# A change to a kernel

A Trainium2 kernel in raw Bass. Each change is traced through the code before it is run; then its result is given, and at the end why.

## The inputs

From the reference program:

~~~python
D_MODEL = 2048
BATCH = 1
SEQ = 256
DEPTH = 1
CHUNK = 64
EPS = 1e-5
HEAD_DIM = 64
N_HEADS = 32
N_KV = 8
GQ = N_HEADS // N_KV
WINDOW = 128
WIN_CHUNKS = WINDOW // CHUNK
Q_DIM = N_HEADS * HEAD_DIM
KV_DIM = N_KV * HEAD_DIM
SSD_EXPAND = 2
D_INNER = SSD_EXPAND * D_MODEL
SSD_HEAD_DIM = 64
SSD_HEADS = D_INNER // SSD_HEAD_DIM
SSD_GROUPS = 8
D_STATE = 128
CONV_K = 4
CONV_DIM = D_INNER + 2 * SSD_GROUPS * D_STATE
SSD_CHUNK = CHUNK
D_FF = 4 * D_MODEL
N_BRANCH = 2
SPLIT_SIZES = (Q_DIM, KV_DIM, KV_DIM, D_INNER, CONV_DIM, SSD_HEADS, N_BRANCH * D_MODEL)
SPLIT_IDX = tuple(int(i) for i in np.cumsum(SPLIT_SIZES)[:-1])
D_IN_PROJ = int(sum(SPLIT_SIZES))
kernel_name = "hybrid_swa_sink_alibi_ssd_gated_merge"
_drawn_inputs = setup_inputs
def setup_inputs(seed: int = 0) -> dict:
    key = jax.random.key(seed)
    ks = jax.random.split(key, 20)
    f32 = jnp.float32
    nrm = lambda k, shape, s: jax.random.normal(k, shape, f32) * s
    dt0 = jnp.exp(jax.random.uniform(ks[8], (SSD_HEADS,), f32) * (math.log(0.1) - math.log(0.001)) + math.log(0.001))
    return {
        "x": nrm(ks[0], (BATCH, SEQ, D_MODEL), 1.0),
        "norm1_w": 1.0 + nrm(ks[1], (D_MODEL,), 0.02),
        "w_in": nrm(ks[2], (D_MODEL, D_IN_PROJ), D_MODEL ** -0.5),
        "gate_bias": nrm(ks[3], (N_BRANCH * D_MODEL,), 0.02),
        "attn_sinks": nrm(ks[4], (N_HEADS,), 1.0),
        "w_o_attn": nrm(ks[5], (Q_DIM, D_MODEL), Q_DIM ** -0.5),
        "conv_w": nrm(ks[6], (CONV_K, CONV_DIM), CONV_K ** -0.5),
        "conv_b": nrm(ks[7], (CONV_DIM,), 0.02),
        "dt_bias": dt0 + jnp.log(-jnp.expm1(-dt0)),
        "a_log": jnp.log(jax.random.uniform(ks[9], (SSD_HEADS,), f32, 1.0, 16.0)),
        "d_skip": 1.0 + nrm(ks[10], (SSD_HEADS,), 0.02),
        "ssd_norm_w": 1.0 + nrm(ks[11], (D_INNER,), 0.02),
        "w_o_ssd": nrm(ks[12], (D_INNER, D_MODEL), D_INNER ** -0.5),
        "w_out": nrm(ks[13], (D_MODEL, D_MODEL), D_MODEL ** -0.5),
        "norm2_w": 1.0 + nrm(ks[14], (D_MODEL,), 0.02),
        "w_up": nrm(ks[15], (D_MODEL, D_FF), D_MODEL ** -0.5),
        "w_down": nrm(ks[16], (D_FF, D_MODEL), D_FF ** -0.5),
        "norm_final_w": 1.0 + nrm(ks[17], (D_MODEL,), 0.02),
    }
def setup_inputs(seed=0):
    import zlib
    import numpy as np
    out = dict(_drawn_inputs(seed))
    spreads = {}
    factors = {'norm1_w': 3.313,
     'gate_bias': 8.0,
     'attn_sinks': 29.536,
     'conv_b': 3.928,
     'd_skip': 200.0,
     'ssd_norm_w': 16.241,
     'norm2_w': 10.053,
     'norm_final_w': 22.412}
    for name, (base, spread) in spreads.items():
        noise = np.random.default_rng([zlib.crc32(name.encode()), seed]).standard_normal(out[name].shape)
        drawn = base * np.exp(spread * noise) if base else spread * noise
        out[name] = __import__('jax').numpy.asarray(drawn.astype(out[name].dtype))
    for name, factor in factors.items():
        out[name] = (out[name] * factor).astype(out[name].dtype)
    return out
~~~

## The kernel

This version passes the check below. Parts that the changes do not touch are left out, as marked.

~~~python
from contextlib import ExitStack
import concourse.bass as bass
from concourse import mybir
F32 = mybir.dt.float32
F32R = mybir.dt.float32r
ALU = mybir.AluOpType
ACT = mybir.ActivationFunctionType
AX = mybir.AxisListType.X
P = 128
T = 256
TT = T // P
D = 2048
KD = D // P
# ... lines 14 to 18 left out
D_INNER = 2 * D
# ... lines 20 to 25 left out
D_FF = 4 * D
# ... lines 27 to 36 left out
D_IN = G0 + 2 * D
PT_BANKS = (0, 1, 3)
RING = 4
SLAB = 1024
# ... lines 41 to 76 left out
def slot_round(phase, i, x):
    return PLAN[phase]["slab0"] // RING + i * (PLAN[phase]["slabs"] // RING) + x // RING
# ... lines 79 to 92 left out
def hybrid_block(nc, x, w_in, w_o_attn, w_o_ssd, w_out, w_up, w_down, sinks, dt_bias, a_log, d_skip, norm_final_w,
                 channel_table, shape_table, out):
    with ExitStack() as ctx:
# ... lines 96 to 100 left out
        raw = sb("raw", [P, RING, SLAB])
        w_hi = sb("w_hi", [P, RING, SLAB], F32R)
        w_lo = sb("w_lo", [P, RING, SLAB], F32R)
# ... lines 104 to 106 left out
        ga = sb("ga", [P, 4096])
# ... lines 108 to 119 left out
        small = sb("small", [P, 32])
# ... lines 121 to 127 left out
        x_sb = xg[:, :].rearrange("p (t n) -> p t n", t=TT)
        gs = xg[:, :].rearrange("p (f n) -> p f n", f=KD)
        ga_f = ga[:, :].rearrange("p (f n) -> p f n", f=KD)
# ... lines 131 to 136 left out
        sm = scr[:, 4480:4544]
        mx, mm_, negm, es, rsum, den, rden = [sm[:, 8 * n:8 * n + 8] for n in range(7)]
        dt_tmp = scr[:, 4544:4544 + 5 * 128]
        p1 = xg[:, 0:1024].rearrange("p (g k) -> p g k", g=GQ)
        pt = xg[:, 1024:2560].rearrange("p (b n) -> p b n", b=3)
        upad = scr[:, 0:1560].rearrange("p (f n) -> p f n", f=6)
        cv = scr[:, 1560:3096].rearrange("p (f n) -> p f n", f=6)
        th = scr[:, 3096:4632].rearrange("p (f n) -> p f n", f=6)
        prev = scr[:, 3096:4632].rearrange("p (c n) -> p c n", c=3)
        btok = scr[:, 4632:4888].rearrange("p (t n) -> p t n", t=TT)
        mt = scr[:, 4888:5912].rearrange("p (t n) -> p t n", t=TT)
        cbm = scr[:, 5912:6040].rearrange("p (t l) -> p t l", t=TT)
        rs = xg[:, 0:1024].rearrange("p (t n) -> p t n", t=TT)
        sz = rs
        yb = xg[:, 1024:2048].rearrange("p (t n) -> p t n", t=TT)
        xdt = xg[:, 2048:3072].rearrange("p (t n) -> p t n", t=TT)
        xd = xg[:, 3072:4096].rearrange("p (t n) -> p t n", t=TT)
        xdec = scr[:, 1560:2584].rearrange("p (t n) -> p t n", t=TT)
        tu = scr[:, 0:1024].rearrange("p (b n) -> p b n", b=2)
        rrow = scr[:, 1024:1280]
        diag = scr[:, 1280:1536].rearrange("p (t n) -> p t n", t=TT)
        junk = scr[:, 2048:4096]
# ... lines 159 to 165 stand in the diff
            gate_ready ya_ready
            pad_zero conv_bc conv_xa conv_xb th_bc th_x silu_bc silu_x rs_ready cb_done bt_done seg_out seg_min
            seg_exp btok_ready cbm_ready mt_ready xt_tr xs_used xdec_ready st_done prev1 prev2 prev3 prev_tmp yd0_done yd1_done
            y_part tz_ready sz_ready yo_done y_ready ssq_g std_g rstd_g yn_ready yt_done y_hi y_lo y_tmp
            m_sum2 m_hi m_lo
            sq2_ready x2t_done h2_hi h2_lo ssq2_sum std2 rstd2 diag_ready rr_done rr_ready
            u_hi u_sq u_lo sq3_ready sq3_dve x3_w ssq3_sum std3 rstd3 out_act out_dve""".split()
        S = {n: sem(n) for n in names}
        raw_landed = [sem(f"raw_landed{s}") for s in range(RING)]
        bank_free = [sem(f"bank_free{b}") for b in range(4)]
        class Chain:
            def __init__(self, eng, s):
                self.eng, self.s, self.base, self.n = eng, s, 0, 0
            def at(self, start):
                self.base, self.n = start, 0
            def link(self, ins):
                self.n += 1
                ins.then_inc(self.s, 1)
                self.eng.wait_ge(self.s, self.base + self.n)
        def width_of(n):
            narrow = isinstance(n, int) and DT_SLAB <= n + RING < DT_SLAB + 4
            return 4 * SSD_HEADS if narrow else SLAB
        def raw_count(slot, phase, i, x):
            return (slot_round(phase, i, x) + 2) * 16
        block = ctx.enter_context(nc.Block())
        def feature_src(w, row_tile, col, width=256, kt=4):
            v = w.rearrange("(k p) n -> p k n", p=P)
            return v[:, row_tile:row_tile + kt, bass.ds(col, width)]
# ... lines 194 to 200 stand in the diff
                if not (isinstance(n, int) and n < RING):
                    sp.wait_ge(S["lo_ready"], n - RING + 1)
                dst = raw[:, slot, :] if dst is None else dst
                sp.dma_start(dst, src).then_inc(raw_landed[slot], 16)
            def feature_job(phase, i, x0, w, col, rows=KD):
                for s in range(rows // 4):
                    load(phase, i, x0 + s, feature_src(w, 4 * s, col),
                         raw[:, (x0 + s) % RING, :].rearrange("p (k n) -> p k n", k=4))
            def token_job(phase, i, x0, w, col, rows=KD, row0=0):
                for s in range(rows // 2):
                    load(phase, i, x0 + s, feature_src(w, row0 + 2 * s, col, 512, 2),
                         raw[:, (x0 + s) % RING, :].rearrange("p (k n) -> p k n", k=2))
            def bc_job(phase, i, x0, g):
                for s in range(4):
                    load(phase, i, x0 + s, feature_src(w_in, 8 * (s % 2), g * STATE + (B0 if s < 2 else C0), STATE, 8),
                         raw[:, (x0 + s) % RING, :].rearrange("p (k n) -> p k n", k=8))
            feature_job("kv", 0, 0, w_in, K0)
            feature_job("kv", 0, 4, w_in, K0 + 256)
            token_job("kv", 0, 8, w_in, V0)
            for s in range(4):
                load("kv", 0, 16 + s, feature_src(w_in, 4 * s, DT0, SSD_HEADS),
                     raw[:, s, 0:4 * SSD_HEADS].rearrange("p (k n) -> p k n", k=4))
            loop(sp, "q", lambda i: feature_job("q", i, 0, w_in, i * 256 + Q0))
            def gate(phase, col):
# ... lines 225 to 227 left out
                loop(sp, phase, body)
            def rows_out(phase, w, rows, col=0):
                def body(i):
                    for k in range(2):
                        feature_job(phase, i, (rows // 4) * k, w, i * 512 + (col + 256 * k), rows)
                loop(sp, phase, body)
            gate("gate_a", G0)
            rows_out("attn_out", w_o_attn, KD)
            bc_job("first_group", 0, 0, 0)
            feature_job("first_group", 0, 4, w_in, X0)
            def group(phase, g, i, last=False):
                feature_job(phase, i, 0, w_in, g * GW + (X0 + 256))
                token_job(phase, i, 4, w_in, g * GW + Z0)
                if not last:
                    bc_job(phase, i, 12, g + 1)
                    feature_job(phase, i, 16, w_in, g * GW + (X0 + GW))
            loop(sp, "group", lambda i: group("group", i, i))
            group("last_group", GROUPS - 1, 0, last=True)
            gate("gate_s", G0 + D)
            rows_out("ssd_out", w_o_ssd, 2 * KD)
            for n in range(4):
                token_job("out", 0, 8 * n, w_out, 512 * n)
                if n == 0:
                    sp.wait_ge(S["m_sum2"], 8)
                    for t in range(TT):
                        sp.dma_start(x_sb[:, t, :], x[0, t * P:(t + 1) * P, :]).then_inc(S["x_loaded" if t == 0 else "x_again"], 16)
                    sp.wait_ge(S["m_lo"], 8)
                    sp.dma_start(wf, norm_final_w.partition_broadcast(P)).then_inc(S["wf_loaded"], 16)
            def down(phase, i, half, nb0):
                for k in range(2):
                    token_job(phase, i, 16 * k, w_down, i * 1024 + (512 * k + 512 * nb0), 2 * KD, half * 2 * KD)
            for half, name in enumerate("ab"):
                for part in range(2):
                    rows_out(f"up_{name}{part}", w_up, KD, half * (D_FF // 2) + part * D)
                if half == 0:
                    loop(sp, "down_a", lambda i: down("down_a", i, 0, 0))
                else:
                    down("down_b", 0, 1, 0)
                    down("down_end", 0, 1, 2)
            for n in range(4):
                for t, name in ((0, "out_act"), (1, "out_dve")):
                    cols = slice(n * 512, (n + 1) * 512)
                    sp.wait_ge(S[name], n + 1)
                    sp.dma_start(out[0, t * P:(t + 1) * P, cols], x_sb[:, t, cols]).then_inc(S["stored"], 16)
            sp.wait_ge(S["stored"], 8 * 16)
        @block.tensor
        def _(pe):
            mm = nc.tensor.matmul
            def split3(out_ap, a_hi, a_lo, b_hi, b_lo, start, stop):
# ... lines 277 to 283 left out
            def feature_job(phase, i, job, acts, side=None, bc=False, before=None):
# ... lines 285 to 287 left out
                for s in range(n):
                    slot = (x0 + s) % RING
                    if before:
                        before(s)
                    pe.wait_ge(S["lo_ready"], slab_no(phase, i, x0 + s) + 1)
                    for c in range(8):
                        col, f, k = (c, s // 2, 8 * (s % 2) + c) if bc else (2 * (c % 4) + c // 4, c // 4, 4 * s + c % 4)
                        w = slice(128 * col, 128 * col + 128)
                        a = acts(k)
                        last = split3(ps[bank][:, f * T:(f + 1) * T], w_hi[:, slot, w], w_lo[:, slot, w],
# ... lines 298 to 302 left out
            def token_job(phase, i, job, acts, side=None, narrow=False, before=None):
# ... lines 304 to 308 left out
                for s in range(n):
                    slot = (x0 + s) % RING
                    if before:
                        before(s)
                    pe.wait_ge(S["lo_ready"], slab_no(phase, i, x0 + s) + 1)
                    for k in range(kts):
                        c = slice(width * k, width * (k + 1))
                        a = acts(kts * s + k)
                        for t in range(TT):
                            last = split3(ps[banks[t]][:, 0:width], a[:, t * P:(t + 1) * P],
                                          a[:, T + t * P:T + (t + 1) * P], w_hi[:, slot, c], w_lo[:, slot, c],
# ... lines 320 to 325 left out
            def x_t(r):
                pe.wait_ge(S["xn_act"], r // 2 + 1)
                pe.wait_ge(S["xn_dve"], r // 2 + 1)
                if r >= 4:
                    pe.wait_ge(S["h_lo"], 2 * (r - 4) + 2)
                for k in range(2):
                    for t in range(TT):
                        last = nc.tensor.transpose(ps[4 + r % 4][:, (2 * k + t) * P:(2 * k + t + 1) * P],
                                                   x_sb[:, t, (2 * r + k) * P:(2 * r + k + 1) * P], ident)
                last.then_inc(S["xt_done"], 1)
            pe.wait_ge(S["tables_loaded"], 32)
# ... lines 337 to 342 left out
            feature_job("kv", 0, 0, h, rest_of_x, before=lambda s: pe.wait_ge(S["h_lo"], 4 * s + 4))
# ... lines 344 to 346 left out
            def scores(j):
# ... lines 348 to 350 left out
                for g, t in order:
                    half = slice(64 * (g % 2), 64 * (g % 2) + 64)
# ... lines 353 to 371 left out
            def values(j):
# ... lines 373 to 377 left out
                for g in range(GQ):
                    half = slice(64 * (g % 2), 64 * (g % 2) + 64)
# ... lines 380 to 395 left out
            def cumsums():
# ... lines 397 to 400 left out
                for c in (0, 2, 1, 3):
                    rows = slice(64 * (c % 2), 64 * (c % 2) + 64)
# ... lines 403 to 435 left out
            def ssd(g, x):
                known0 = isinstance(g, int) and g == 0
                if x == 1:
# ... lines 439 to 446 left out
                    for c in range(N_CHUNKS):
                        rows = slice(64 * (c % 2), 64 * (c % 2) + 64)
                        tok = slice(c * CHUNK, (c + 1) * CHUNK)
# ... lines 450 to 461 left out
                if x == 9:
# ... lines 463 to 466 left out
                    for c in range(3):
                        rows = slice(64 * (c % 2), 64 * (c % 2) + 64)
# ... lines 469 to 471 left out
                if x == 13:
                    pe.wait_ge(S["prev3"], g + 1)
                    for c in range(1, N_CHUNKS):
                        rows = slice(64 * (c % 2), 64 * (c % 2) + 64)
# ... lines 476 to 486 left out
            def y_diag(t):
                for c in (2 * t, 2 * t + 1):
                    rows = slice(64 * (c % 2), 64 * (c % 2) + 64)
                    for r in range(HPG):
                        cols = slice(64 * r, 64 * r + 64)
                        last = mm(ps[7 if t == 0 else 4][rows, cols], mt[rows, t, cols], xdt[rows, t, cols],
# ... lines 493 to 510 left out
            def x2_t(nb):
                for b in PLAN["out"]["jobs"][nb][1]:
                    pe.wait_ge(bank_free[b], bank_use("out", 0, nb, b) + 1)
                for q in range(2):
# ... lines 515 to 517 left out
                    for k in range(2):
                        for t in range(TT):
                            last = nc.tensor.transpose(ps[4 + r % 4][:, (2 * k + t) * P:(2 * k + t + 1) * P],
                                                       x_sb[:, t, (2 * r + k) * P:(2 * r + k + 1) * P], ident)
# ... lines 522 to 546 left out
            loop(pe, "down_a", down("down_a", 16))
            loop(pe, "up_b0", two_jobs("up_b0", a32))
            loop(pe, "up_b1", two_jobs("up_b1", a32))
            down("down_b", 32)(0)
            down("down_end")(0)
        @block.scalar
        def _(act):
            activation = nc.scalar.activation
            def split(phase, i, x):
                n = slab_no(phase, i, x)
                if isinstance(n, int) and n + RING >= N_SLABS:
                    return
                slot = x % RING
                act.wait_ge(S["slab_used"], n + 1)
                act.wait_ge(raw_landed[slot], raw_count(slot, phase, i, x))
                w = width_of(n)
                activation(w_hi[:, slot, 0:w], raw[:, slot, 0:w], ACT.Copy).then_inc(S["hi_ready"], 1)
            act.dma_start(const[:, :], shape_table[:, 0:C_COLS]).then_inc(S["tables_loaded"], 16)
            act.dma_start(neg_all, shape_table[:, C_NEG:C_NEG + NEG_COLS]).then_inc(S["rows_loaded"], 16)
            act.dma_start(chan[:, :], channel_table).then_inc(S["tables_loaded"], 16)
            act.dma_start(sink_b[:, :], sinks.partition_broadcast(P)).then_inc(S["rows_loaded"], 16)
# ... lines 568 to 575 stand in the diff
            activation(small[:, 2:4], small[:, 0:2], ACT.Sqrt, scale=1.0 / D, bias=const[:, C_EPS:C_EPS + 1]) \
                .then_inc(S["std1_ready"], 1)
            act.wait_ge(S["rstd1_ready"], 1)
            for n in range(4):
# ... lines 580 to 588 stand in the diff
                               scale=chan[:, V_N1 + k:V_N1 + k + 1]).then_inc(S["h_hi"], 1)
            for x in range(20):
                if x == 15:
                    act.wait_ge(S["slab_used"], 16)
                    for t in range(TT):
                        activation(vs[:, t, :], ps[2 + t][:, :], ACT.Copy).then_inc(bank_free[2 + t], 1)
                if x == 19:
                    act.wait_ge(S["rows_loaded"], 80)
                    activation(dt_tmp[:, 64:128], dt_tmp[:, 64:128], ACT.Exp).then_inc(S["neg_a"], 1)
                    act.wait_ge(S["dt_v"], 1)
                    activation(dt_tmp[:, 256:384], dt_tmp[:, 256:384], ACT.Exp, scale=-1.0).then_inc(S["dt_e"], 1)
                split("kv", 0, x)
            def attention(i, x):
# ... lines 602 to 608 stand in the diff
                                       accum_out=rsum[:, g:g + 1])
                            activation(p1[:, g, :], p1[:, g, :], ACT.Exp, scale=0.125, bias=negm[:, 4 + g:5 + g],
                                       accum_out=rsum[:, 4 + g:5 + g])
                        activation(es, es, ACT.Exp).then_inc(S["exp_done"], 1)
                    if x == "probs":
                        act.wait_ge(S["pt_done"], j + 1)
                        activation(pt[:, 0, :], ps[PT_BANKS[0]][:, :], ACT.Copy)
                        activation(pt[:, 2, :], ps[PT_BANKS[2]][:, :], ACT.Copy).then_inc(S["pt_act"], 1)
                    if x == "values":
                        act.wait_ge(S["pv_done"], j + 1)
                        activation(act32[:, bass.ds(2 * j, 2), 0:T], ps[7][:, :].rearrange("p (f t) -> p f t", f=2),
                                   ACT.Copy).then_inc(S["attn_hi"], 1)
            def q_body(i):
                for x in range(4):
                    if x == 3:
                        attention(i, "probs")
                        act.wait_ge(S["slab_used"], slab_no("q", i, 3) + 1)
                        if not (isinstance(i, int) and i == 0):
                            act.wait_ge(S["scores_done"], i)
                        activation(qt[:, :, :], ps[2][:, :].rearrange("p (f t) -> p f t", f=2), ACT.Copy) \
                            .then_inc(bank_free[2], 1)
# ... lines 630 to 663 left out
            act.wait_ge(S["half_ready"], 1)
# ... lines 665 to 674 left out
            def conv_in(phase, i, x, bank, f0):
                act.wait_ge(S["slab_used"], slab_no(phase, i, x) + 1)
                activation(upad[:, f0:f0 + 2, 4:4 + T], ps[bank][:, :].rearrange("p (f t) -> p f t", f=2), ACT.Copy) \
# ... lines 678 to 688 left out
            def ssd(g, x, phase, i, last=False):
                if x == 1:
                    act.wait_ge(S["cb_done"], g + 1)
                    activation(btok[:, :, :], ps[6][:, P:P + T].rearrange("p (t n) -> p t n", t=TT), ACT.Copy) \
# ... lines 693 to 702 left out
                if x == 9:
                    act.wait_ge(S["st_done"], g + 1)
                    activation(prev[:, 0, :], ps[4][:, :], ACT.Copy).then_inc(S["prev1"], 1)
# ... lines 706 to 714 left out
                if x == 16:
                    for t in range(TT):
                        act.wait_ge(S["y_ready"], 2 * g + t + 1)
                        activation(xdt[:, t, :], yb[:, t, :], ACT.Square, accum_out=small[:, 4 + t:5 + t]) \
                            .then_inc(S["ssq_g"], 1)
                    act.wait_ge(S["ssq_g"], 2 * g + 2)
                    activation(small[:, 6:8], small[:, 4:6], ACT.Sqrt, scale=1.0 / GW, bias=const[:, C_EPS4:C_EPS4 + 1]) \
                        .then_inc(S["std_g"], 1)
                if x == 18:
                    act.wait_ge(S["rstd_g"], g + 1)
                    for t in range(TT):
                        activation(yb[:, t, :], yb[:, t, :], ACT.Copy, scale=small[:, 8 + t:9 + t]).then_inc(S["yn_ready"], 1)
                if x == 19:
# ... lines 728 to 730 left out
                    for f in range(4):
                        activation(act32[:, bass.ds(4 * g + f, 1), 0:T],
                                   ps[6 + f // 2][:, (f % 2) * T:(f % 2 + 1) * T].unsqueeze(1), ACT.Copy,
# ... lines 734 to 744 left out
            def ssd_out_body(i):
                for k in range(2):
                    for x in range(8 * k, 8 * k + 8):
                        if x == 8 * k + 7:
                            act.wait_ge(S["m_sum2"], 2 * i + (k + 1))
                            activation(act16[:, bass.ds(4 * i + 2 * k, 2), 0:T], ga_f[:, bass.ds(4 * i + 2 * k, 2), :],
                                       ACT.Copy, scale=0.5).then_inc(S["m_hi"], 1)
                        split("ssd_out", i, x)
            loop(act, "ssd_out", ssd_out_body)
            def x2_side(nb):
                for q in range(2):
                    r = 2 * nb + q
                    act.wait_ge(S["x2t_done"], r + 1)
                    for k in (2 * r, 2 * r + 1):
                        activation(act32[:, k, 0:T], ps[4 + r % 4][:, (k % 2) * T:(k % 2 + 1) * T], ACT.Copy,
                                   scale=chan[:, V_N2 + k:V_N2 + k + 1]).then_inc(S["h2_hi"], 1)
            def squares(phase, job, nb, done, tiles=TT):
                for b in PLAN[phase]["jobs"][job][1]:
                    act.wait_ge(bank_free[b], bank_use(phase, 0, job, b) + 1)
                for t in range(tiles):
# ... lines 765 to 767 left out
                    activation(junk[:, (n % 4) * 512:(n % 4 + 1) * 512], x_sb[:, t, nb * 512:(nb + 1) * 512], ACT.Square,
                               accum_out=ssq[:, t, nb:nb + 1]).then_inc(S[done], 1)
# ... lines 770 to 776 left out
            def end_of_norm():
                x2_side(3)
                act.wait_ge(S["ssq2_sum"], 1)
                activation(small[:, 12:14], small[:, 10:12], ACT.Sqrt, scale=1.0 / D, bias=const[:, C_EPS:C_EPS + 1]) \
# ... lines 781 to 800 left out
            for phase, nb0 in (("down_b", 0), ("down_end", 2)):
# ... lines 802 to 806 left out
                if nb0 == 0:
                    activation(small[:, 24:25], const[:, C_EPS:C_EPS + 1], ACT.Sqrt)
            act.wait_ge(S["ssq3_sum"], 1)
            activation(small[:, 20:22], small[:, 18:20], ACT.Sqrt, scale=1.0 / D, bias=const[:, C_EPS:C_EPS + 1]) \
                .then_inc(S["std3"], 1)
            act.wait_ge(S["rstd3"], 1)
            act.wait_ge(S["x3_w"], 8)
            for n in range(4):
                cols = slice(n * 512, (n + 1) * 512)
                activation(x_sb[:, 0, cols], x_sb[:, 0, cols], ACT.Copy, scale=small[:, 22:23]).then_inc(S["out_act"], 1)
        @block.vector
        def _(dve):
            v = nc.vector
            stt = v.scalar_tensor_tensor
            tt = v.tensor_tensor
            def split(phase, i, x):
                n = slab_no(phase, i, x)
                if isinstance(n, int) and n + RING >= N_SLABS:
                    return
                w = width_of(n)
                slot = x % RING
                dve.wait_ge(S["hi_ready"], n + RING + 1)
                tt(w_lo[:, slot, 0:w], raw[:, slot, 0:w], w_hi[:, slot, 0:w].bitcast(F32), ALU.subtract) \
                    .then_inc(S["lo_ready"], 1)
# ... lines 831 to 839 stand in the diff
            for n in range(4):
# ... lines 841 to 851 stand in the diff
                    op1=ALU.subtract).then_inc(S["h_lo"], 1)
            v.tensor_scalar(chan[:, V_GB:V_SN], chan[:, V_GB:V_SN], 0.5, None, ALU.mult).then_inc(S["half_ready"], 1)
            a_exp, bias_b = dt_tmp[:, 64:128], dt_tmp[:, 0:64]
            val, e, sq, pol = [dt_tmp[:, 128 * n:128 * n + 128] for n in (1, 2, 3, 4)]
            v3 = lambda ap: ap.rearrange("p (t h) -> p t h", t=TT)
            for x in range(20):
                if x in (3, 7):
                    b = x // 4
                    dve.wait_ge(S["slab_used"], x + 1)
                    for par in range(2):
                        for half in range(2):
                            last = v.tensor_copy(ks[64 * half:64 * half + 64, 2 * b:2 * b + 2, par, :],
                                                 f2(ps[b][64 * par:64 * par + 64, :]))
                    last.then_inc(bank_free[b], 1)
                if x == 19:
                    dve.wait_ge(S["slab_used"], 20)
                    dve.wait_ge(S["rows_loaded"], 80)
                    for t in range(TT):
                        tt(v3(val)[:, t, :], ps[t][:, 0:64], bias_b, ALU.add).then_inc(bank_free[t], 1)
                    dve.wait_ge(bank_free[0], 2)
                    dve.wait_ge(bank_free[1], 2)
                    stt(out=e, in0=val, scalar=-1.0, in1=val, op0=ALU.mult, op1=ALU.max).then_inc(S["dt_v"], 1)
                    dve.wait_ge(S["dt_e"], 1)
                    chain.link(v.tensor_scalar(sq, e, 2.0, None, ALU.add))
                    chain.link(v.reciprocal(sq, sq))
                    chain.link(tt(e, e, sq, ALU.mult))
                    chain.link(tt(sq, e, e, ALU.mult))
                    chain.link(v.tensor_scalar(pol, sq, 1.0 / 17, None, ALU.mult))
                    for c in (15, 13, 11, 9, 7, 5, 3):
                        chain.link(stt(out=pol, in0=pol, scalar=1.0 / c, in1=sq, op0=ALU.add, op1=ALU.mult))
                    chain.link(stt(out=pol, in0=pol, scalar=1.0, in1=e, op0=ALU.add, op1=ALU.mult))
                    chain.link(v.tensor_scalar(val, val, 0.0, None, ALU.max))
                    chain.link(stt(out=dt_t[:, :, :], in0=v3(pol), scalar=2.0, in1=v3(val), op0=ALU.mult, op1=ALU.add))
                    dve.wait_ge(S["neg_a"], 1)
                    stt(out=a_t[:, :, :], in0=dt_t[:, :, :], scalar=-1.0,
                        in1=a_exp.unsqueeze(1).to_broadcast([P, TT, SSD_HEADS]), op0=ALU.mult, op1=ALU.mult) \
                        .then_inc(S["a_ready"], 1)
                split("kv", 0, x)
            attn0 = chain.n
            ATTN_STEPS = 5
            def attention(i, x):
                known = isinstance(i, int)
# ... lines 894 to 900 stand in the diff
                        chain.link(v.reciprocal(rden, den))
                        tt(p0[:, :, :], p0[:, :, :], rden[:, 0:4].unsqueeze(2).to_broadcast([P, GQ, P]), ALU.mult)
                        tt(p1[:, :, :], p1[:, :, :], rden[:, 4:8].unsqueeze(2).to_broadcast([P, GQ, T]), ALU.mult) \
                            .then_inc(S["probs_ready"], 1)
                    if x == 3:
                        dve.wait_ge(S["pt_done"], j + 1)
                        v.tensor_copy(pt[:, 1, :], ps[PT_BANKS[1]][:, :]).then_inc(S["pt_dve"], 1)
                if x == 3 and not (known and not 1 <= i < N_KV + 1):
                    j = i - 1
                    chain.at(attn0 + j * ATTN_STEPS)
                    dve.wait_ge(S["scores_done"], j + 1)
                    for g in range(GQ):
                        slope = const[:, bass.ds(4 * j + (C_SLOPE + g), 1)]
                        stt(out=p0[:, g, :], in0=negd[0], scalar=slope, in1=ps[4][:, g * P:(g + 1) * P],
                            op0=ALU.mult, op1=ALU.add)
                        last = stt(out=p1[:, g, :], in0=negd[1], scalar=slope,
                                   in1=ps[5 + g % 2][:, (g // 2) * T:(g // 2 + 1) * T], op0=ALU.mult, op1=ALU.add)
                    chain.link(last)
                    v.tensor_reduce(mx[:, 0:4], p0[:, :, :], AX, ALU.max)
                    chain.link(v.tensor_reduce(mx[:, 4:8], p1[:, :, :], AX, ALU.max))
                    sink = sink_b[:, bass.ds(4 * j, 4)].unsqueeze(1).to_broadcast([P, 2, 4])
                    two = lambda ap: ap.rearrange("p (t g) -> p t g", t=2)
                    chain.link(stt(out=two(mm_), in0=two(mx), scalar=0.125, in1=sink, op0=ALU.mult, op1=ALU.max))
                    tt(two(es), sink, two(mm_), ALU.subtract)
                    v.tensor_scalar(negm, mm_, -1.0, None, ALU.mult).then_inc(S["shift_ready"], 1)
                    chain.n = 0
                if x == 3 and not (known and not 2 <= i < N_KV + 2):
                    j = i - 2
                    dve.wait_ge(S["attn_hi"], j + 1)
                    tt(act32[:, bass.ds(2 * j, 2), T:2 * T], f2(ps[7][:, :]),
                       act32[:, bass.ds(2 * j, 2), 0:T].bitcast(F32), ALU.subtract).then_inc(S["attn_lo"], 1)
            def q_body(i):
                for x in range(4):
                    attention(i, x)
                    if isinstance(i, int) and i == 1 and x == 0:
# ... lines 936 to 939 left out
                        tt(dec_t[:, :, :], ps[7][:, 128:256].rearrange("p (t h) -> p t h", t=TT), acs_t[:, :, :],
                           ALU.subtract).then_inc(S["dec_in"], 1)
# ... lines 942 to 949 left out
            def attn_out_body(i):
                for k in range(2):
                    for x in range(4 * k, 4 * k + 4):
                        if x == 4 * k + 3:
# ... lines 954 to 956 left out
                            stt(out=dst, in0=dst, scalar=1.0, in1=f2(ps[bank][:, :]), op0=ALU.add, op1=ALU.mult) \
# ... lines 958 to 963 left out
            def conv(fts, cols, done, base, bank):
                step = 0
                for tap in range(CONV_K):
                    for n, f in enumerate(fts):
                        src = upad[:, f, 1 + tap:1 + tap + T]
                        w = chan[:, bass.ds(cols[n] * CONV_K + (V_CW + tap), 1)]
                        if tap == 0:
                            ins = v.tensor_scalar(cv[:, f, :], src, w, chan[:, bass.ds(cols[n] + V_CB, 1)], ALU.mult, ALU.add)
                        else:
                            dve.wait_ge(S[done], base + step - len(fts) + 1)
                            ins = stt(out=cv[:, f, :], in0=src, scalar=w, in1=cv[:, f, :], op0=ALU.mult, op1=ALU.add)
# ... lines 975 to 979 left out
            def silu_bc(n):
                dve.wait_ge(S["th_bc"], n + 1)
                stt(out=cv[:, 4:6, :], in0=th[:, 4:6, :], scalar=1.0, in1=cv[:, 4:6, :], op0=ALU.add, op1=ALU.mult) \
# ... lines 983 to 997 left out
            def per_head(table, t, g, rows=slice(0, P)):
                n = rows.stop - rows.start
                return table[rows, t, bass.ds(g * HPG, HPG)].unsqueeze(2).to_broadcast([n, HPG, 64])
            def ssd(g, x, phase, i, last=False):
                if x == 1 or x == 2:
                    t = x - 1
                    dve.wait_ge(S["cb_done"], g + 1)
                    tt(heads(mt[:, t, :]), heads(ps[4 + t][:, :]), per_head(acs_t, t, g), ALU.subtract) \
                        .then_inc(S["seg_out"], 1)
                if x == 2:
                    dve.wait_ge(S["btok_ready"], g + 1)
                    tt(cbm[:, :, :], ps[6][:, 0:P].rearrange("p (t l) -> p t l", t=TT),
# ... lines 1010 to 1012 left out
                if x == 5:
                    dve.wait_ge(S["cbm_ready"], g + 1)
                    dve.wait_ge(S["seg_exp"], g + 1)
                    for t in range(TT):
                        tt(heads(mt[:, t, :]), heads(mt[:, t, :]),
                           cbm[:, t, :].unsqueeze(1).to_broadcast([P, HPG, 64]), ALU.mult).then_inc(S["mt_ready"], 1)
                if x == 6:
                    dve.wait_ge(S["th_x"], g + 1)
                    stt(out=cv[:, 0:4, :], in0=th[:, 0:4, :], scalar=1.0, in1=cv[:, 0:4, :], op0=ALU.add, op1=ALU.mult) \
                        .then_inc(S["silu_x"], 1)
                if x == 7:
                    dve.wait_ge(S["xt_tr"], g + 1)
                    for t in range(TT):
                        src = heads(ps[7 - t][:, :])
                        tt(heads(xdt[:, t, :]), src, per_head(dt_t, t, g), ALU.mult).then_inc(S["xs_used"], 1)
                        d = dskip_b[:, bass.ds(g * HPG, HPG)].unsqueeze(2).to_broadcast([P, HPG, 64])
                        tt(heads(xd[:, t, :]), src, d, ALU.mult).then_inc(S["xs_used"], 1)
                if x == 9 or x == 10:
# ... lines 1031 to 1035 left out
                    tt(heads(prev[:, c, :]), heads(prev[:, c - 1, :]), d, ALU.mult).then_inc(S["prev_tmp"], 1)
                    dve.wait_ge(S["prev_tmp"], 2 * g + c)
                    tt(prev[:, c, :], prev[:, c, :], ps[4 + c][:, :], ALU.add).then_inc(S["prev2" if c == 1 else "prev3"], 1)
                    if c == 2:
                        dve.wait_ge(S["yd0_done"], g + 1)
                        tt(yb[:, 0, :], ps[7][:, :], xd[:, 0, :], ALU.add).then_inc(S["y_part"], 1)
                if x == 11:
                    for t in range(TT):
                        dve.wait_ge(S["tz_ready"], 2 * g + t + 1)
                        stt(out=sz[:, t, :], in0=sz[:, t, :], scalar=1.0, in1=ps[2 + t][:, :], op0=ALU.add, op1=ALU.mult) \
                            .then_inc(bank_free[2 + t], 1)
                if x == 13:
                    dve.wait_ge(S["yd1_done"], g + 1)
                    tt(yb[:, 1, :], ps[4][:, :], xd[:, 1, :], ALU.add).then_inc(S["y_part"], 1)
                    for t in range(TT):
                        rows = slice(64, P) if t == 0 else slice(0, P)
                        tt(heads(mt[rows, t, :]), heads(ps[5 + t][rows, :]), per_head(ea_t, t, g, rows), ALU.mult) \
                            .then_inc(S["y_part"], 1)
                if x == 14:
                    dve.wait_ge(S["y_part"], 4 * g + 4)
                    for t in range(TT):
                        rows = slice(64, P) if t == 0 else slice(0, P)
                        tt(yb[rows, t, :], yb[rows, t, :], mt[rows, t, :], ALU.add).then_inc(S["y_tmp"], 1)
                    for t in range(TT):
# ... lines 1060 to 1062 left out
                        tt(yb[:, t, :], yb[:, t, :], sz[:, t, :], ALU.mult).then_inc(S["y_ready"], 1)
                if x == 15 and not last:
                    conv_bc(g + 1, g + 1, phase, i, 2)
                if x == 17:
                    dve.wait_ge(S["std_g"], g + 1)
                    v.reciprocal(small[:, 8:10], small[:, 6:8]).then_inc(S["rstd_g"], 1)
                    if not last:
                        silu_bc(g + 1)
                if x == 19:
                    if not last:
                        conv_x(g + 1, 0, g + 1, phase, i, 3)
                    for f in range(4):
                        dve.wait_ge(S["y_hi"], 4 * g + (2 * (f // 2) + 2))
                        ft = bass.ds(4 * g + f, 1)
                        stt(out=act32[:, ft, T:2 * T], in0=ps[6 + f // 2][:, (f % 2) * T:(f % 2 + 1) * T].unsqueeze(1),
                            scalar=chan[:, bass.ds(4 * g + (V_SN + f), 1)], in1=act32[:, ft, 0:T].bitcast(F32),
                            op0=ALU.mult, op1=ALU.subtract).then_inc(S["y_lo"], 1)
# ... lines 1080 to 1097 left out
            def ssd_out_body(i):
                for k in range(2):
                    for x in range(8 * k, 8 * k + 8):
                        if x == 8 * k + 7:
                            bank = 2 + k
                            n = 2 * i + k
                            ft = bass.ds(4 * i + 2 * k, 2)
                            dve.wait_ge(S["slab_used"], slab_no("ssd_out", i, x) + 1)
                            stt(out=gs[:, ft, :], in0=gs[:, ft, :], scalar=1.0, in1=f2(ps[bank][:, :]), op0=ALU.add,
                                op1=ALU.mult).then_inc(bank_free[bank], 1)
                            dve.wait_ge(bank_free[bank], bank_use("ssd_out", i, k, bank) + 1)
                            tt(ga_f[:, ft, :], ga_f[:, ft, :], gs[:, ft, :], ALU.add).then_inc(S["m_sum2"], 1)
                            dve.wait_ge(S["m_hi"], n + 1)
                            stt(out=act16[:, ft, T:2 * T], in0=ga_f[:, ft, :], scalar=0.5,
                                in1=act16[:, ft, 0:T].bitcast(F32), op0=ALU.mult, op1=ALU.subtract).then_inc(S["m_lo"], 1)
                        split("ssd_out", i, x)
            loop(dve, "ssd_out", ssd_out_body)
            def add_residual(phase, i, k, x, nb):
                dve.wait_ge(S["slab_used"], slab_no(phase, i, x) + 1)
                banks = PLAN[phase]["jobs"][k][1]
                for t in range(TT):
                    dst = x_sb[:, t, bass.ds(nb * 512, 512)]
                    tt(dst, dst, ps[banks[t]][:, :], ALU.add).then_inc(bank_free[banks[t]], 1)
            def x2_side(nb):
                for k in range(4 * nb, 4 * nb + 4):
                    dve.wait_ge(S["h2_hi"], 2 * (k // 2) + 2)
# ... lines 1124 to 1135 stand in the diff
            def end_of_norm():
                x2_side(3)
                dve.wait_ge(S["sq2_ready"], 8)
                v.tensor_reduce(small[:, 10:12], ssq[:, :, :], AX, ALU.add).then_inc(S["ssq2_sum"], 1)
                dve.wait_ge(S["std2"], 1)
                v.reciprocal(small[:, 14:16], small[:, 12:14]).then_inc(S["rstd2"], 1)
                dve.wait_ge(S["rstd2"], 1)
                for t in range(TT):
                    last = v.tensor_scalar(diag[:, t, :], ident, small[:, 14 + t:15 + t], None, ALU.mult)
                last.then_inc(S["diag_ready"], 1)
            def up(phase, n0, dst, ft0):
                def body(i):
                    for k in range(2):
                        for x in range(4 * k, 4 * k + 4):
                            if phase == "up_a0" and isinstance(i, int) and i == 0 and x == 0:
                                end_of_norm()
                            if phase == "up_a0" and isinstance(i, int) and i == 0 and x == 2:
                                dve.wait_ge(S["rr_done"], 1)
                                v.tensor_copy(rrow, ps[4][:, 0:T]).then_inc(S["rr_ready"], 1)
                            if x == 4 * k + 3:
                                bank = PLAN[phase]["jobs"][k][1][0]
# ... lines 1157 to 1161 left out
                                stt(out=t, in0=f2(ps[bank][:, :]), scalar=0.0,
# ... lines 1163 to 1166 left out
                                tt(t, t, t, ALU.mult).then_inc(S["u_sq"], 1)
                                dve.wait_ge(S["u_sq"], n + 1)
                                ft = bass.ds(4 * i + (ft0 + 2 * k), 2)
                                tt(dst[:, ft, T:2 * T], t, dst[:, ft, 0:T].bitcast(F32), ALU.subtract) \
# ... lines 1171 to 1184 left out
            dve.wait_ge(S["wf_loaded"], 16)
            for phase, nb0 in (("down_b", 0), ("down_end", 2)):
                for k in range(2):
# ... lines 1188 to 1192 left out
                    cols = slice(nb * 512, (nb + 1) * 512)
                    if nb < 3:
                        for t in range(TT):
                            dve.wait_ge(S["sq3_ready"], 2 * nb + t + 1)
                            tt(x_sb[:, t, cols], x_sb[:, t, cols], wf[:, cols], ALU.mult).then_inc(S["x3_w"], 1)
                    else:
                        bank = PLAN[phase]["jobs"][k][1][1]
                        dve.wait_ge(bank_free[bank], bank_use(phase, 0, k, bank) + 1)
                        stt(out=junk[:, 1536:2048], in0=x_sb[:, 1, cols], scalar=1.0, in1=x_sb[:, 1, cols],
                            op0=ALU.mult, op1=ALU.mult, accum_out=ssq[:, 1, 3:4]).then_inc(S["sq3_dve"], 1)
                        dve.wait_ge(S["sq3_ready"], 7)
                        dve.wait_ge(S["sq3_dve"], 1)
            v.tensor_reduce(small[:, 18:20], ssq[:, :, :], AX, ALU.add).then_inc(S["ssq3_sum"], 1)
            for t in range(TT):
                tt(x_sb[:, t, cols], x_sb[:, t, cols], wf[:, cols], ALU.mult).then_inc(S["x3_w"], 1)
            dve.wait_ge(S["std3"], 1)
            v.reciprocal(small[:, 22:24], small[:, 20:22]).then_inc(S["rstd3"], 1)
            dve.wait_ge(S["x3_w"], 8)
            dve.wait_ge(S["rstd3"], 1)
            for n in range(4):
                cols = slice(n * 512, (n + 1) * 512)
                v.tensor_scalar(x_sb[:, 1, cols], x_sb[:, 1, cols], small[:, 23:24], None, ALU.mult) \
# ... lines 1215 to 1256 left out
def kernel(**inputs):
# ... lines 1258 to 1288 left out
    args.append(nc.dram_tensor("out", (1, T, D), F32, kind="ExternalOutput").ap())
# ... lines 1290 to 1292 left out
~~~

## The check

Each version is built for the chip and then run in the instruction-level simulator with its race detector on. The run must end, and the outputs must be finite and agree with the reference within bounds. A version can fail by a data race, a semaphore race, a deadlock, NaN or inf, wrong values, a read of memory that it has not written, or a refusal by the build. The simulator fills memory that was never written with NaN and refuses most reads of bytes that still belong to an earlier tile. The race detector takes semaphore waits and drains, with what follows from them, as order. Queue order serves between TensorE's matmuls and transposes, except in the row-tile case below; on another engine it does not order a compute instruction's write after an earlier compute instruction's read, whatever the distance. It also counts as data races, when nothing orders them, two engines on one PSUM bank and 32-partition quadrant, reads included; two matmuls from different row tiles of one tiling mode into one bank and quadrant; and two Pool instructions in which different Q7 cores both read or both write the same 16 partitions, the cores being counted from each operand's start partition. A wait on an engine's compute instruction covers its earlier compute instructions. Most reads of SBUF or PSUM bytes last written under another tensor's name are refused, padding included.

## Change 1, to the kernel above

~~~diff
--- before.py
+++ after.py
@@ -159,7 +159,7 @@
         wf = ga[:, 0:D]
         names = """x_loaded tables_loaded rows_loaded x_again wf_loaded stored
             hi_ready lo_ready slab_used
-            ssq1_act ssq1_dve std1_ready rstd1_ready xn_act xn_dve xt_done h_hi h_lo half_ready
+            ssq1_act ssq1_part ssq1_dve std1_ready rstd1_ready xn_act xn_dve xt_done h_hi h_lo half_ready
             k_kept v_kept dt_v dt_e dt_ready a_ready neg_a cums_done acs_ready tot_copied ea_ready dec_in dec_ready tail_b
             even_scores kc_ready vc_ready scores_done biased max_done shift_ready es_ready exp_done den_ready rden_ready
             probs_ready pt_done pt_act pt_dve pv_done attn_hi attn_lo
@@ -194,7 +194,9 @@
         @block.sync
         def _(sp):
             sp.dma_start(x_sb[:, 0, :], x[0, 0:P, :]).then_inc(S["x_loaded"], 16)
-            sp.dma_start(x_sb[:, 1, :], x[0, P:T, :]).then_inc(S["x_again"], 16)
+            for n in range(2):
+                cols = slice(n * D // 2, (n + 1) * D // 2)
+                sp.dma_start(x_sb[:, 1, cols], x[0, P:T, cols]).then_inc(S["x_again"], 16)
             def load(phase, i, xs, src, dst=None):
                 n = slab_no(phase, i, xs)
                 slot = xs % RING
@@ -568,8 +570,12 @@
             act.dma_start(dskip_b[:, :], d_skip.partition_broadcast(P)).then_inc(S["rows_loaded"], 16)
             act.dma_start(dt_tmp[:, 0:64], dt_bias.partition_broadcast(P)).then_inc(S["rows_loaded"], 16)
             act.dma_start(dt_tmp[:, 64:128], a_log.partition_broadcast(P)).then_inc(S["rows_loaded"], 16)
+            def first_slab(slot):
+                act.wait_ge(raw_landed[slot], 16)
+                activation(w_hi[:, slot, :], raw[:, slot, :], ACT.Copy).then_inc(S["hi_ready"], 1)
             act.wait_ge(S["x_loaded"], 16)
             activation(ga[:, 0:D], x_sb[:, 0, :], ACT.Square, accum_out=small[:, 0:1]).then_inc(S["ssq1_act"], 1)
+            first_slab(0)
             act.wait_ge(S["ssq1_act"], 1)
             act.wait_ge(S["ssq1_dve"], 1)
             act.wait_ge(S["tables_loaded"], 32)
@@ -580,9 +586,8 @@
                 cols = slice(n * 512, (n + 1) * 512)
                 activation(x_sb[:, 0, cols], x_sb[:, 0, cols], ACT.Copy, scale=small[:, 2:3]).then_inc(S["xn_act"], 1)
             for r in range(KD // 2):
-                if r < RING:
-                    act.wait_ge(raw_landed[r], 16)
-                    activation(w_hi[:, r, :], raw[:, r, :], ACT.Copy).then_inc(S["hi_ready"], 1)
+                if 2 <= r <= RING:
+                    first_slab(r - 1)
                 act.wait_ge(S["xt_done"], r + 1)
                 for k in (2 * r, 2 * r + 1):
                     activation(act16[:, k, 0:T], ps[4 + r % 4][:, (k % 2) * T:(k % 2 + 1) * T], ACT.Copy,
@@ -602,7 +607,7 @@
                 known = isinstance(i, int)
                 if not (known and not 2 <= i < N_KV + 2):
                     j = i - 2
-                    if x == 0:
+                    if x == 1:
                         act.wait_ge(S["shift_ready"], j + 1)
                         for g in range(GQ):
                             activation(p0[:, g, :], p0[:, g, :], ACT.Exp, scale=0.125, bias=negm[:, g:g + 1],
@@ -831,9 +836,18 @@
             def f2(ap):
                 return ap.rearrange("p (f t) -> p f t", f=2)
             chain = Chain(dve, sem("dve_step"))
-            dve.wait_ge(S["x_again"], 16)
-            stt(out=ga[:, D:2 * D], in0=x_sb[:, 1, :], scalar=1.0, in1=x_sb[:, 1, :], op0=ALU.mult, op1=ALU.mult,
-                accum_out=small[:, 1:2]).then_inc(S["ssq1_dve"], 1)
+            def first_slab(slot):
+                dve.wait_ge(S["hi_ready"], slot + 1)
+                tt(w_lo[:, slot, :], raw[:, slot, :], w_hi[:, slot, :].bitcast(F32), ALU.subtract) \
+                    .then_inc(S["lo_ready"], 1)
+            for n in range(2):
+                dve.wait_ge(S["x_again"], 16 * (n + 1))
+                stt(out=ga[:, D + n * D // 2:D + (n + 1) * D // 2], in0=x_sb[:, 1, n * D // 2:(n + 1) * D // 2],
+                    scalar=1.0, in1=x_sb[:, 1, n * D // 2:(n + 1) * D // 2], op0=ALU.mult, op1=ALU.mult,
+                    accum_out=small[:, 16 + n:17 + n]).then_inc(S["ssq1_part"], 1)
+            dve.wait_ge(S["ssq1_part"], 2)
+            tt(small[:, 1:2], small[:, 16:17], small[:, 17:18], ALU.add).then_inc(S["ssq1_dve"], 1)
+            first_slab(0)
             dve.wait_ge(S["std1_ready"], 1)
             v.reciprocal(small[:, 2:4], small[:, 2:4]).then_inc(S["rstd1_ready"], 1)
             dve.wait_ge(S["rstd1_ready"], 1)
@@ -841,11 +855,8 @@
                 cols = slice(n * 512, (n + 1) * 512)
                 v.tensor_scalar(x_sb[:, 1, cols], x_sb[:, 1, cols], small[:, 3:4], None, ALU.mult).then_inc(S["xn_dve"], 1)
             for k in range(KD):
-                if k % 2 == 0 and k // 2 < RING:
-                    slot = k // 2
-                    dve.wait_ge(S["hi_ready"], slot + 1)
-                    tt(w_lo[:, slot, :], raw[:, slot, :], w_hi[:, slot, :].bitcast(F32), ALU.subtract) \
-                        .then_inc(S["lo_ready"], 1)
+                if k % 2 == 0 and 2 <= k // 2 <= RING:
+                    first_slab(k // 2 - 1)
                 dve.wait_ge(S["h_hi"], 2 * (k // 2) + 2)
                 stt(out=act16[:, k, T:2 * T], in0=ps[4 + (k // 2) % 4][:, (k % 2) * T:(k % 2 + 1) * T],
                     scalar=chan[:, V_N1 + k:V_N1 + k + 1], in1=act16[:, k, 0:T].bitcast(F32), op0=ALU.mult,
@@ -894,7 +905,7 @@
                 if not (known and not 2 <= i < N_KV + 2):
                     j = i - 2
                     chain.at(attn0 + j * ATTN_STEPS)
-                    if x == 2:
+                    if x == 1:
                         dve.wait_ge(S["exp_done"], j + 1)
                         chain.n = 3
                         chain.link(tt(den, rsum, es, ALU.add))
@@ -1124,12 +1135,13 @@
                     stt(out=act32[:, k, T:2 * T], in0=ps[4 + (k // 2) % 4][:, (k % 2) * T:(k % 2 + 1) * T],
                         scalar=chan[:, V_N2 + k:V_N2 + k + 1], in1=act32[:, k, 0:T].bitcast(F32), op0=ALU.mult,
                         op1=ALU.subtract).then_inc(S["h2_lo"], 1)
-            dve.wait_ge(S["x_loaded"], 32)
-            dve.wait_ge(S["x_again"], 32)
             for n in range(4):
                 for x in range(8 * n, 8 * n + 8):
                     if n and x == 8 * n + 1:
                         x2_side(n - 1)
+                    if x == 7:
+                        dve.wait_ge(S["x_loaded"], 32)
+                        dve.wait_ge(S["x_again"], 48)
                     if x == 8 * n + 7:
                         add_residual("out", 0, n, x, n)
                     split("out", 0, x)
~~~

### Trace

1. Hunks in order.
 - Names: adds semaphore `ssq1_part`.
 - SP: the load of `x_sb[:, 1, :]` becomes two column halves of 1024 fp32, each adding 16 to `x_again`.
 - ACT start: `first_slab(slot)` does the hi split of slabs 0 to 3; slot 0 moves to just after the ACT square.
 - ACT r loop: `first_slab(r - 1)` for r = 2, 3, 4.
 - ACT attention: the Exp block moves from x 0 to x 1.
 - DVE start: the square sum is done in two halves into `small[:, 16:18]`, then added into `small[:, 1:2]`; `first_slab(0)` follows.
 - DVE k loop: `first_slab(k // 2 - 1)` at k = 4, 6, 8.
 - DVE attention: the normalise block moves from x 2 to x 1.
 - DVE "out": the waits on `x_loaded` and `x_again` move to x 7, and the latter becomes 48.

2. SP load. The lines are `sp.dma_start(x_sb[:, 1, cols], x[0, P:T, cols]).then_inc(S["x_again"], 16)` for n = 0 and 1, back to back, with no wait between. Both are in flight together: n = 0 writes columns 0:1024, n = 1 writes 1024:2048. The shapes are [128, 1024] on both sides, inside the tile, with no cast, so they are legal on the SP queue.

3. The consumer is `dve.wait_ge(S["x_again"], 16 * (n + 1))`. At n = 0 this waits for 16, then the `stt` reads `x_sb[:, 1, 0:1024]`. Does 16 mean that the first half has landed? The semaphore starts at 0 and can be raised by either DMA to a total of 32. Sixteen may be the whole of the first DMA, the whole of the second, or a mixture of engine completions of both.
 The Trainium skill's DMA page states that completion is not FIFO per issuing engine, and that with two DMAs in flight on one semaphore a partial wait can pass on the later DMA's increments; it asks for one semaphore per in-flight slot. Both transfers have 128 partitions, so each runs on 16 engines, and that fact gives no order between them.
 No other line orders them: SP waits on nothing between the two, and the DVE waits on nothing else before the `stt`. So the wait for 16 can be met by different increments, and the read of columns 0:1024 is not ordered after their write. The threshold 32 at n = 1 is sound, since it needs both.

4. Do other waits of the printed code share that shape? `tables_loaded` is waited at 32 with two DMAs adding to it, and `rows_loaded` at 80, five transfers' worth. `stored` is waited at 128 for eight. `raw_landed` is per slot, and a reload of a slot follows `sp.wait_ge(S["lo_ready"], n - RING + 1)`. Before the change the two x tiles had a semaphore each, `x_loaded` and `x_again`. The new wait at 16 is the only printed one that takes part of a sum from unordered DMAs.

5. Square sums. The two `stt` write `ga[:, 2048:3072]` and `ga[:, 3072:4096]`, disjoint from ACT's `ga[:, 0:D]`. Their accumulators are `small[:, 16]` and `small[:, 17]`. The printed uses of `small` are 0:4, 4:10, 10:16, 18:24 and 24, so these columns are free in what is shown. `dve.wait_ge(S["ssq1_part"], 2)` precedes the `tt` that reads both, so the same-engine read-after-write is waited for. The sum goes to column 1 and raises `ssq1_dve`, which ACT waits for before its Sqrt of `small[:, 0:2]`. The values would be the full sum over 2048. The later in-place `tensor_scalar` on `x_sb[:, 1, cols]` also lies behind that wait at 2.

6. First slabs: can they deadlock? ACT slot 0 needs `raw_landed[0]` at 16; SP loads slots 0 to 3 without a wait, since `n < RING`. ACT then raises `hi_ready` to 1 before it waits on `ssq1_dve`; DVE raises `ssq1_dve` before its own `first_slab(0)`. There is no cycle.
 Then ACT does slot 1 at r = 2, slot 2 at r = 3 and slot 3 at r = 4, and DVE does the same at k = 4, 6, 8. The counts reach 4 in order, as `split` expects with `n + RING + 1`.
 PE's kv slab s first waits `h_lo` at 4s + 4, which means k up to 4s + 3, that is r = 2s + 1. Slab s (s ≥ 1) is split at r = s + 1, never later than that. For s = 3, r = 4 against 7. The `lo_ready` wait adds no cycle.

7. Attention. For i = 2, j = 0: DVE raised `shift_ready` at i = 1, x 3. ACT at i = 2, x 1 waits for 1, runs the Exps and raises `exp_done`. DVE at x 1 calls `attention` before later work, waits `exp_done` at 1, sets `chain.n = 3` and links from the same base as before, because `chain.at` is called on each entry. `probs_ready` follows, then PE's transposes, then `pt_done`, which ACT "probs" and DVE x 3 wait for.
 Could ACT depend on a DVE split that sits behind `exp_done`? The tail of ACT's q loop is left out, but `split` on ACT waits on `slab_used` and `raw_landed`. Slab x 1 of trip i on PE needs only the `lo_ready` of an earlier split, four slabs back. Middle trip i = 5 and last trip i = 9 have the same shape. PE's own attention calls are left out, so nothing more is claimed of them.

8. Phase "out". `x_again` ends at 32 from the start plus 16 from the reload, which is 48, so the constant agrees; `x_loaded` ends at 32. The waits now sit at x 7, ahead of `add_residual("out", 0, 0, 7, 0)`, the first printed DVE touch of the reloaded `x_sb`; `x2_side(0)` comes at x 9 and reads PSUM.
 SP issues the reload after slab 7's load, whose `lo_ready` need is met by DVE splits that come before x 7, so it does not block. `m_sum2` at 8 was raised in the previous phase. Nothing fails here.

9. Weighing. The count, capacity, chain and ordering questions close except one: `dve.wait_ge(S["x_again"], 16 * (n + 1))` at n = 0, fed by two unordered DMAs on one semaphore. It is an ambiguous wait in the structure of the program, whatever times the transfers take, and it occurs near the start. The unordered read of `x_sb[:, 1, 0:1024]` is its consequence, so a data-race report is the second candidate. The forecast is that the check stops with a semaphore race on `x_again`; a pass would need the detector to take same-queue DMAs as completing in order, which the Trainium skill denies.

Verdict before the run: it fails with a semaphore race (chance of passing: 7 in 100).

### Result

The version failed with a semaphore race.

~~~text
SemaphoreRace: DVE (I-9943) waits for semaphore $103 x_again >= 16, which can be met by SP (I-53) (incremented it to 16) and also by SP (I-54) (incremented it to 32): on hardware the wait may pass after either.
~~~

## Trying a fix

Step 3 found this fault: I-53 and I-54 are the two column-half loads, and I-9943 is the DVE wait at 16 on $103, `x_again`. The second half needs its own semaphore; `x_again` then ends at 32, so its later threshold 48 must follow.

~~~diff
--- before.py
+++ after.py
@@ -158,5 +158,5 @@
         junk = scr[:, 2048:4096]
         wf = ga[:, 0:D]
-        names = """x_loaded tables_loaded rows_loaded x_again wf_loaded stored
+        names = """x_loaded tables_loaded rows_loaded x_again x_half wf_loaded stored
             hi_ready lo_ready slab_used
             ssq1_act ssq1_part ssq1_dve std1_ready rstd1_ready xn_act xn_dve xt_done h_hi h_lo half_ready
@@ -197,5 +197,5 @@
             for n in range(2):
                 cols = slice(n * D // 2, (n + 1) * D // 2)
-                sp.dma_start(x_sb[:, 1, cols], x[0, P:T, cols]).then_inc(S["x_again"], 16)
+                sp.dma_start(x_sb[:, 1, cols], x[0, P:T, cols]).then_inc(S["x_half" if n else "x_again"], 16)
             def load(phase, i, xs, src, dst=None):
                 n = slab_no(phase, i, xs)
@@ -842,5 +842,5 @@
                     .then_inc(S["lo_ready"], 1)
             for n in range(2):
-                dve.wait_ge(S["x_again"], 16 * (n + 1))
+                dve.wait_ge(S["x_half" if n else "x_again"], 16)
                 stt(out=ga[:, D + n * D // 2:D + (n + 1) * D // 2], in0=x_sb[:, 1, n * D // 2:(n + 1) * D // 2],
                     scalar=1.0, in1=x_sb[:, 1, n * D // 2:(n + 1) * D // 2], op0=ALU.mult, op1=ALU.mult,
@@ -1142,5 +1142,5 @@
                     if x == 7:
                         dve.wait_ge(S["x_loaded"], 32)
-                        dve.wait_ge(S["x_again"], 48)
+                        dve.wait_ge(S["x_again"], 32)
                     if x == 8 * n + 7:
                         add_residual("out", 0, n, x, n)
~~~

Each half is now awaited on a semaphore that only its own DMA raises at that point. The reload adds to `x_again` only after `m_sum2` reaches 8, hence after the first wait, and 16 + 16 meets the new threshold 32. One more semaphore is used, a small risk. The moved attention blocks and left-out lines may hide a second fault, but their printed order holds, so a pass is likely. Chance of passing: 87 in 100.

The patched version passed the check.

The pass confirms that the wait at 16 is no longer ambiguous, and that the other hunks pass together with it; none was tested alone, and the patched version was not run on a chip. The patch cures the fault: it gives each half its own count and keeps both loads in flight, at the price of one more semaphore. It gives up no part of the change.

## Why change 1 failed

The rule that decides is the Trainium skill's DMA page: a partial count on a semaphore shared by DMAs in flight does not show which bytes landed. Before the change each of the two x loads had its own semaphore, which protected the lines.

A run on a chip could go wrong: the first `stt` could square stale bytes of `x_sb[:, 1, 0:1024]`, giving a wrong `small[:, 16:17]` and thus a wrong row scale. That is not run.

The trace in hindsight. Step 3 decided it, and its finding holds. One of its ways to 16, the whole of the second load alone, goes too far for a chip: both loads run on the same 16 engines, and on each engine the second load's increment lands after the first's; nothing orders the engines against each other, so a mixture of both loads can still reach 16 early. Recounted: 16 + 16 + 16 gave 48 for `x_again` in the failing version and 16 + 16 gives 32 in the patched one; halves of 1024 columns; slab 3 split at r = 4 against the `h_lo` wait of 16 reached at r = 7. The result settles that the checker does not take the increments of these two SP loads on one semaphore as landing in order. Step 7 rested partly on left-out ACT and PE lines, and step 5 on printed uses of `small` only; the patched version keeps both the attention move and columns 16 and 17, and it passed.

To carry over. When several loads in flight share a semaphore, as the pieces of a split load may, check every wait below the full sum: where nothing orders the loads' increments, only the total of all increments in flight, of the counts on that semaphore, shows that a given piece has landed. A piece consumed early, on a wait for its own count, needs its own semaphore, or the other loads' increments must be ordered after the wait or after the increments that it counts.
